# A change to a kernel

A Trainium2 kernel in raw Bass. Each change is traced through the code before it is run; then its result is given, and at the end why.

## The inputs

From the reference program:

~~~python
D_MODEL = 1024
BATCH = 1
SEQ = 256
DEPTH = 1
MEM_LEN = 256
HEAD_DIM = 64
LRU_WIDTH = D_MODEL // 2
LRU_BLOCKS = 8
LRU_BLOCK_W = LRU_WIDTH // LRU_BLOCKS
CONV_W = 4
LRU_C = 8.0
MOBA_HEADS = 4
MOBA_WIDTH = MOBA_HEADS * HEAD_DIM
MOBA_BLOCK = 256
MOBA_TOPK = 3
Q_CHUNK = 128
MEM_HEADS = 4
MEM_WIDTH = MEM_HEADS * HEAD_DIM
MIX_WIDTH = LRU_WIDTH + MOBA_WIDTH + MEM_WIDTH
IN_WIDTH = 2 * LRU_WIDTH + 3 * MOBA_WIDTH + MEM_WIDTH
D_FF = ((8 * D_MODEL // 3 + 127) // 128) * 128
NORM_EPS = 1e-6
DEPTH_2 = 2
CHUNK = 64
Q_BLOCK = 128
EPS = 1e-6
MAX_OFFSET = 4096
HG_HEADS = 4
HG_DK = 128
HG_DV = 128
HG_WIDTH = HG_HEADS * HG_DV
MLA_HEADS = 8
MLA_NOPE = 64
MLA_ROPE = 32
MLA_V = 64
MLA_Q_LORA = 384
MLA_KV_LORA = 256
MLA_DQK = MLA_NOPE + MLA_ROPE
MLA_WIDTH = MLA_HEADS * MLA_V
ROPE_BASE = 10000.0
N_EXPERTS = 16
N_GROUPS = 4
EXPERTS_PER_GROUP = N_EXPERTS // N_GROUPS
TOPK_GROUPS = 1
TOP_K = 2
D_EXPERT = 512
IN_COLS = int(sum(IN_SIZES))
_drawn_inputs = setup_inputs
def setup_inputs(seed=0):
    out = dict(first_inputs(seed))
    for name, value in second_inputs(seed + 1).items():
        if name != "x":
            out[name + "_2"] = value
    return out
def setup_inputs(seed=0):
    import zlib
    import numpy as np
    out = dict(_drawn_inputs(seed))
    spreads = {}
    factors = {'ffn1_norm': 3.167,
     'mix_norm': 4.784,
     'mem_norm': 8.0,
     'lru_a_b': 27.211,
     'lru_x_b': 21.348,
     'moba_q_norm': 6.528,
     'moba_k_norm': 4.124,
     'mem_q_norm': 5.165,
     'mem_k_norm': 8.0,
     'ffn2_norm': 3.191,
     'norm1_g_2': 4.068,
     'hg_lb_logits_2': 4.631,
     'hg_norm_g_2': 29.069,
     'q_norm_g_2': 21.704,
     'kv_norm_g_2': 19.268,
     'final_g_2': 8.724,
     'lru_conv_b': 3.359,
     'norm2_g_2': 8.0,
     'router_bias_2': 8.0}
    for name, (base, spread) in spreads.items():
        noise = np.random.default_rng([zlib.crc32(name.encode()), seed]).standard_normal(out[name].shape)
        drawn = base * np.exp(spread * noise) if base else spread * noise
        out[name] = __import__('jax').numpy.asarray(drawn.astype(out[name].dtype))
    for name, factor in factors.items():
        out[name] = (out[name] * factor).astype(out[name].dtype)
    return out
~~~

## The kernel

This version passes the check below. Parts that the changes do not touch are left out, as marked.

~~~python
from contextlib import ExitStack
import numpy as np
import concourse.bass as bass
from concourse import mybir
F32 = mybir.dt.float32
F32R = mybir.dt.float32r
I32 = mybir.dt.int32
U8 = mybir.dt.uint8
ALU = mybir.AluOpType
ACT = mybir.ActivationFunctionType
AX = mybir.AxisListType
P = 128
SEQ = 256
T = SEQ // P
D = 1024
KC = D // P
EPS = 1e-6
HD = 64
LW = 512
LC = LW // P
LRU_C = 8.0
DFF = 2816
LAYERS = 2
HGH, DK = 4, 128
QL, KVL, ROPE, NOPE, MV = 384, 256, 32, 64, 64
MH = 8
DQK = NOPE + ROPE
# ... lines 28 to 55 left out
def build(nc, a):
    ctx = ExitStack()
    with ctx:
# ... lines 59 to 62 left out
        bank = [ctx.enter_context(nc.psum_tensor(f"bank{i}", [P, 512], F32)) for i in range(8)]
# ... lines 64 to 66 left out
        xn = sb("xn", [P, T, D])
# ... lines 68 to 73 left out
        ident = sb("ident", [P, P])
# ... lines 75 to 83 left out
        stat = sb("stat", [P, 8, 32])
        lbc = sb("lbc", [P, 8, HGH])
        lruc = sb("lruc", [P, 10, LC])
        level_mask = sb("level_mask", [P, 8, P])
        chunk_seg = sb("chunk_seg", [P, HGH * SEQ], U8)
        dist = sb("dist", [P, T, SEQ])
# ... lines 90 to 104 left out
        def view(at, *shape):
            n = int(np.prod(shape))
            assert at + n <= ARENA, (at, shape)
            v = arena[:, at:at + n]
            if len(shape) == 2:
                v = v.rearrange("p (a b) -> p a b", b=shape[1])
            if len(shape) == 3:
                v = v.rearrange("p (a b c) -> p a b c", b=shape[1], c=shape[2])
            if len(shape) == 4:
                v = v.rearrange("p (a b c d) -> p a b c d", b=shape[1], c=shape[2], d=shape[3])
            return v
# ... lines 116 to 123 left out
        hT_lo = rounded("hT_lo", 14336, KC, SEQ)
# ... lines 125 to 129 left out
        abrow = view(17664, LAYERS, P)
        mixT = view(0, KC, SEQ)
# ... lines 132 to 147 stand in the diff
        li = view(22544, LC, SEQ)
        lt = view(2048, LC, SEQ)
        lt2 = view(3072, LC, SEQ)
        gel = view(5120, LC, SEQ)
        lru_w_all = view(24576, 2, LC, P)
# ... lines 153 to 226 left out
        before = view(24096, P)
# ... lines 228 to 244 left out
        two = [b[:, :].rearrange("p (a c) -> p a c", a=2) for b in bank]
# ... lines 246 to 274 left out
        SMALL_IN = 16 * (1 + 3 + 4)
        def col(name, i=0, n=1):
            tile, at, _ = rows[name]
            return pcol[:, tile, at + i:at + i + n]
        stream, place, total = [], {}, 0
# ... lines 280 to 298 left out
        def dense(name, w_in, w_out):
            swiglu_tiles(name, DFF // FB,
                         lambda i, c: cols(w_in, i * (2 * FB) + c * FB, FB),
                         lambda i, c: cols(w_in, i * (2 * FB) + (DFF + c * FB), FB),
                         lambda i, c: rws(w_out, i * (2 * FB) + c * FB, FB // P))
# ... lines 304 to 312 stand in the diff
            w2 = a["w_in_2"][l]
# ... lines 314 to 340 left out
        tiles_used = sem("tiles_used")
        ada_full = [sem(f"ada_full{n}") for n in range(2)]
        block = ctx.enter_context(nc.Block())
        def slot_view(pos, kind):
            w = ring[:, pos % RING, :]
            if kind == 3 * QL:
                return w[:, 0:3 * QL].rearrange("p (k n) -> p k n", k=3)
# ... lines 348 to 354 stand in the diff
            pe=(("gathered", KC), ("pos_turned", 2), ("pos_bc", NE // 2), ("w_psum", NE), ("m_hidT", NE), ("scattered", NE), ("put_round", len(QUARTER))),
# ... lines 356 to 366 left out
            return 6 * WIDE.index(e) + FIRST.index(kind)
# ... lines 368 to 374 stand in the diff
        split_tiles = w_in_tiles + layer_tiles[0] + layer_tiles[1]
        split_no = {name: j for j, name in enumerate(split_tiles)}
        own_hi = [f"w_out{n}.{l}" for l in range(LAYERS) for n in range(2)]
        hi_turn = {name: j % 2 for j, name in enumerate((z for z in split_tiles if z not in own_hi), 1)}
# ... lines 379 to 387 left out
        def _(sp):
            sp.dma_start(x[:, :, :], a["x"][0].rearrange("(t p) d -> p t d", p=P)).then_inc(s["x_in"], 16)
            sp.wait_ge(s["zeroed"], 1)
# ... lines 391 to 405 left out
            for entry in stream:
# ... lines 407 to 410 left out
                if len(entry) == 4:
                    _, gate, up, down = entry
# ... lines 413 to 450 left out
                _, n, gate, up, down = entry
# ... lines 452 to 491 left out
        def _(pool):
            done = [0]
            def link(ins):
                done[0] += 1
                ins.then_inc(s["pool_chain"], 1)
                pool.wait_ge(s["pool_chain"], done[0])
# ... lines 498 to 517 left out
            inv = np.float32(10000.0) ** (-np.arange(16, dtype=np.float32) / np.float32(16))
# ... lines 519 to 578 left out
        def _(act):
            A = act.activation
            def used(name):
                pos = place[name[0]] + name[1] if isinstance(name, tuple) else place[name]
                act.wait_ge(tiles_used, pos + 1)
# ... lines 584 to 613 left out
            def root(run):
                act.wait_ge(s["ms"], run)
                A(stat[:, 2, :], stat[:, 1, :], ACT.Sqrt).then_inc(s["root"], 1)
# ... lines 617 to 654 left out
            def split(name, after=None, halves=(0, 1)):
                pos, j = place[name], split_no[name]
                act.wait_ge(ring_full[pos % RING], 16 * (pos // RING + 1))
                used(after or split_tiles[j - 2])
                for half in halves:
                    c = slice(half * TILE // 2, (half + 1) * TILE // 2)
                    A(mix_hi(name)[:, c], ring[:, pos % RING, c], ACT.Copy).then_inc(s["mix_hi"], 1)
# ... lines 662 to 669 left out
                def split(i, q):
                    act.wait_ge(ring_full[(pos0 + q) % RING], 16 * i + 16 * ((pos0 + q) // RING + 1))
                    if q >= 2:
                        act.wait_ge(tiles_used, RING * i + (pos0 + q - 1))
                    for half in range(2):
                        c = slice(half * TILE // 2, (half + 1) * TILE // 2)
                        A(w_hi[:, q % 2, c], ring[:, (pos0 + q) % RING, c], ACT.Copy).then_inc(s["w_hi"], 1)
                def silu(i, c):
                    p = c % 2
                    act.wait_ge(tiles_used, RING * i + (pos0 + ffn_pos(n, "gate", c) + 1))
# ... lines 680 to 704 left out
            def sparse(l):
# ... lines 706 to 718 left out
                def expert_input(k):
                    act.wait_ge(s["gathered"], KC * l + k + 1)
                    A(xg[:, k, 0:2 * SEQ], IN_BANK[k][:, :], ACT.Identity, scale=modp[:, 1, k:k + 1],
                      bias=modp[:, 0, k:k + 1]).then_inc(s["xg_act"], 1)
# ... lines 723 to 805 left out
            def softmax_exp(event, run, src, dst, rows_, scale):
                act.wait_ge(s[event], run)
                for r in rows_:
                    ins = A(dst[:, r, :], src(r), ACT.Exp, bias=stat[:, 4, r:r + 1], scale=scale,
                            accum_out=stat[:, 5, r:r + 1])
# ... lines 811 to 813 left out
            act.wait_ge(s["zeroed"], 1)
# ... lines 815 to 821 left out
            roots = iter(range(1, 100))
            act.wait_ge(s["x_in"], 16)
            A(xn[:, 0, :], x[:, 0, :], ACT.Square, scale=D ** -0.5, accum_out=stat[:, 0, 0:1]).then_inc(s["sq"], 4)
# ... lines 825 to 833 left out
            act.wait_ge(s["zeroed"], 3)
            A(ccol[:, :], col("c", 0, KC), ACT.Silu).then_inc(s["csilu"], 1)
            n1 = DFF // FB
            ffn("ffn1", n1, 0, lambda: root(mem_root))
            for k in range(KC):
                if k % 2 == 0:
                    act.wait_ge(s["xnT"], 4 + k // 2 + 1)
                ins = A(memT[:, k, :], bank[4 + k // 2][:, (k % 2) * SEQ:(k % 2 + 1) * SEQ], ACT.Copy, scale=col("mem", k))
                if k % 2:
                    ins.then_inc(s["memT"], 1)
            norm()
# ... lines 845 to 908 stand in the diff
            norm()
            turn_parts(4, gain("ffn2"))
            ffn("ffn2", n1, n1)
            for l in range(LAYERS):
# ... lines 913 to 927 left out
                if l == 0:
                    act.wait_ge(s["ada_turned"], 3)
                    A(ada_rows, bank[3][:, :], ACT.Copy).then_inc(s["ada_rows"], 1)
# ... lines 931 to 955 left out
                def gate_out(n, src):
                    used(f"gates{n}.{l}")
                    A(G[:, :, n // 4, (n % 4) * FB:(n % 4 + 1) * FB],
                      src[:, :].rearrange("p (t c) -> p t c", t=T), ACT.Tanh, scale=0.5).then_inc(s["gates"], 1)
# ... lines 960 to 974 left out
                for n, L in enumerate(LEVELS):
# ... lines 976 to 1002 left out
                    elif n < 7:
                        act.wait_ge(s["mla_max"], 3 * l + n - 3)
                        for h in (range(MH), range(4), range(4, MH))[n - 4]:
                            p_, r = (p_first, h) if n == 4 else (p_second, MH + h)
                            ins = A(p_[:, h, :], p_[:, h, :], ACT.Exp, bias=stat[:, 4, r:r + 1],
                                    scale=DQK ** -0.5, accum_out=stat[:, 5, r:r + 1])
# ... lines 1009 to 1052 left out
        def _(pe):
            mm, tr = pe.matmul, pe.transpose
# ... lines 1055 to 1087 left out
            def by_feature(name, out, x_lo, turned=None):
                w = mix_parts(name)
                h_parts = (hT_hi, x_lo)
                order = [(j, k) for j in range(2) for k in range(KC)]
                if turned is not None:
                    order = [(j, k) for k in range(KC) for j in range(2)]
                for j, k in order:
                    if turned is not None and j == 0 and k % 2 == 0:
                        pe.wait_ge(s["hT_lo"], 4 * turned + k // 2 + 1)
                    for m, (wp, hp) in enumerate(PARTS):
                        ins = mm(out[:, j * SEQ:(j + 1) * SEQ], w[wp][:, k, j * P:(j + 1) * P], h_parts[hp][:, k, :],
                                 start=k == 0 and m == 0 and (turned is None or j == 0), stop=k == KC - 1 and m == 2,
                                 skip_group_check=turned is not None)
                ins.then_inc(tiles_used, 1)
            def by_token(name, out, x_lo):
                w = mix_parts(name)
                h_parts = (hT_hi, x_lo)
                for t in range(T):
                    for k in range(KC):
                        for m, (hp, wp) in enumerate(PARTS):
                            ins = mm(out[:, t * FB:(t + 1) * FB], h_parts[hp][:, k, t * P:(t + 1) * P], w[wp][:, k, :],
                                     start=k == 0 and m == 0, stop=k == KC - 1 and m == 2)
                ins.then_inc(tiles_used, 1)
# ... lines 1111 to 1145 left out
            def rows_product(pos, lhs, out, start, stop, i=0, by_quarter=False):
                landed(pos, i)
                w = slot_view(pos, 1024)
                for t, half in QUARTERS:
                    for kk in range(2):
                        ins = mm(out[2 * t + half][:, :], lhs[:, kk, t * P:(t + 1) * P],
                                 w[:, kk, half * 512:(half + 1) * 512],
                                 start=start and kk == 0, stop=stop and kk == 1)
                    if by_quarter and (t, half) != QUARTERS[-1]:
                        ins.then_inc(s["acc_quarter"], 1)
                ins.then_inc(tiles_used, 1)
# ... lines 1157 to 1443 left out
            pe.wait_ge(s["ident"], 1)
# ... lines 1445 to 1459 left out
            mem_product("mem_kv0", bank[1])
            pe.wait_ge(s["x"], 4)
            mem_product("mem_kv1", bank[2])
# ... lines 1463 to 1540 stand in the diff
            ffn("ffn2", n1, n1, 2)
            for l in range(LAYERS):
                run = l + 1
                turn()
                by_feature(f"proj0.{l}", bank[0], hT_lo_l, turned=3 + l)
                by_feature(f"proj1.{l}", bank[1], hT_lo_l)
                if l == 0:
                    ada_sums(1, bank[3])
                by_feature(f"proj6.{l}", bank[2], hT_lo_l)
# ... lines 1550 to 1592 left out
                def mla_scores(part):
                    for h in (range(MH), range(4), range(4, MH))[part]:
                        t, keys = (1, SEQ) if part else (0, P)
# ... lines 1596 to 1697 left out
                for n in range(4):
                    pe.wait_ge(s["mT_dve"], 4 * l + n + 1)
                    rows_parts(f"w_out{n}.{l}", [z[:, 2 * n:2 * n + 2, :] for z in mT_parts], acc, n == 0, n == 3,
                               by_quarter=n == 3)
# ... lines 1702 to 1712 left out
                pe.wait_ge(s["small_loads"], SMALL_IN)
# ... lines 1714 to 1756 left out
        def _(v):
            done = [0]
            def link(ins):
                done[0] += 1
                ins.then_inc(s["dve_chain"], 1)
                v.wait_ge(s["dve_chain"], done[0])
            ts, tt, stt, cp = v.tensor_scalar, v.tensor_tensor, v.scalar_tensor_tensor, v.tensor_copy
            M, AD = ALU.mult, ALU.add
# ... lines 1765 to 1781 stand in the diff
            as_rows = lambda z: z.rearrange("p t (h k q) -> p (t h) q k", h=2, k=4)
            def mean_square(t):
                squares[0] += 1
                roots[0] += 1
                v.wait_ge(s["sq"], 2 * squares[0])
                stt(stat[:, 2, t:t + 1], stat[:, 0, t:t + 1], EPS, stat[:, 1, t:t + 1], AD, AD).then_inc(s["ms"], 1)
            def scale_of(t):
                ms, root, inv, fix = [stat[:, n, t:t + 1] for n in (2, 3, 4, 6)]
                v.wait_ge(s["root"], roots[0])
                link(v.reciprocal(inv, root))
# ... lines 1792 to 1794 left out
                tt(inv, inv, fix, M).then_inc(s["inv"], 1)
                v.wait_ge(s["inv"], invs[0])
                c = slice(0, 512)
                ts(xn[:, t, c], x[:, t, c], inv, None, M).then_inc(s["xn"], 1)
# ... lines 1799 to 1839 left out
            def turn_parts(run, turned, scale, ks=range(KC)):
                for k in ks:
# ... lines 1842 to 1845 left out
                    if k % 2:
                        ins.then_inc(s["hT_lo"], 1)
            def turn_parts_biased(turned, scale, bias):
                for k in range(0, KC, 2):
# ... lines 1850 to 1856 left out
                    ins.then_inc(s["hT_lo"], 1)
            def split(name, halves=(0, 1)):
                pos, j = place[name], split_no[name]
                for half in halves:
                    v.wait_ge(s["mix_hi"], 2 * j + half + 1)
                    c = slice(half * TILE // 2, (half + 1) * TILE // 2)
                    ins = tt(w_lo[:, pos % RING, c], ring[:, pos % RING, c], mix_hi(name)[:, c].bitcast(F32), ALU.subtract)
                if halves[-1]:
                    ins.then_inc(s["mix_lo"], 1)
# ... lines 1866 to 1874 left out
                def split(i, q):
                    for half in range(2):
                        v.wait_ge(s["w_hi"], 2 * RING * i + (2 * (3 * base + q) + half + 1))
                        c = slice(half * TILE // 2, (half + 1) * TILE // 2)
                        slot = (pos0 + q) % RING
                        ins = tt(w_lo[:, slot, c], ring[:, slot, c], w_hi[:, q % 2, c].bitcast(F32), ALU.subtract)
                    ins.then_inc(s["w_lo"], 1)
# ... lines 1882 to 2027 left out
            def add_to_x(scale, whole_done, out=acc, behind_first=lambda half: None):
                for t, half in ((0, 0), (0, 1), (1, 0), (1, 1)):
# ... lines 2030 to 2035 left out
                    stt(xs, out[2 * t + half][:, :], scale, xs, M, AD).then_inc(s["x"], 1)
                    if t == 0:
                        behind_first(half)
            def add_gated_to_x(whole_done):
                for t, half in ((0, 0), (0, 1), (1, 0), (1, 1)):
# ... lines 2041 to 2047 left out
                    tt(x[:, t, c], x[:, t, c], xn[:, t, c], AD).then_inc(s["x"], 1)
            def modulation(l):
# ... lines 2050 to 2054 left out
                stt(modc[:, l, 32:40], modc[:, l, 32:40], 1.0, col("n2", 8 * l, 8), AD, M).then_inc(s["mod"], 1)
                v.wait_ge(s["mod"], l + 1)
            def gate_diag(l, c0):
                tt(diag[:, :, :], ident[:, :].unsqueeze(1).broadcast_to([P, KC, P]),
                   modc[:, l, c0:c0 + KC].unsqueeze(2).broadcast_to([P, KC, P]), M).then_inc(s["diag"], 1)
# ... lines 2060 to 2067 left out
            def rope_angles():
                v.wait_ge(s["patterns"], 2)
                v.wait_ge(s["small_loads"], SMALL_IN)
# ... lines 2071 to 2087 left out
                cp(stat[:, 6, 0:1], stat[:, 7, 0:1]).then_inc(s["small_in"], 1)
# ... lines 2089 to 2092 left out
            v.memset(prow[:, :, :], 0.0).then_inc(s["zeroed"], 1)
            v.memset(lru_w_all[:, :, :, :], 0.0).then_inc(s["zeroed"], 1)
            v.memset(row_pick[:, 0:12], 0.0)
            v.memset(row_pick[:, 12:13], 1.0)
            v.memset(row_pick[:, 13:], 0.0).then_inc(s["zeroed"], 1)
# ... lines 2098 to 2103 left out
            cp(pcol[:, :, :].rearrange("p a b -> p (a b)"), bank[0][:, 0:2 * P])
            cp(abcol[:, :, :].rearrange("p a b -> p (a b)"), bank[1][:, 0:LAYERS * 48]).then_inc(s["pcol"], 1)
            v.wait_ge(s["pcol"], 1)
            turn_parts(1, 0, gain("ffn1"))
            def memory_rows():
                v.wait_ge(s["mem_in"], 16)
                normalise(memx, memn).then_inc(s["xn"], 1)
            n1 = DFF // FB
            ffn("ffn1", n1, 0, (memory_rows,))
# ... lines 2113 to 2125 stand in the diff
            l0, l1 = col("lb", 0, 4), col("lb", 4, 4)
            link(tt(lbc[:, 4, :], l0, l1, ALU.max))
            tt(lbc[:, 0, :], l0, lbc[:, 4, :], ALU.subtract)
# ... lines 2129 to 2137 stand in the diff
            link(tt(lbc[:, 3, :], lbc[:, 3, :], lbc[:, 4, :], M))
            link(tt(lbc[:, 5, :], lbc[:, 2, :], lbc[:, 3, :], AD))
            tt(lbc[:, 0, :], lbc[:, 2, :], lbc[:, 2, :], ALU.subtract)
# ... lines 2141 to 2237 stand in the diff
            add_to_x(1.0, lambda: used("w_out1"), MIX_ACC)
# ... lines 2239 to 2242 left out
            add_to_x(0.5, lambda: v.wait_ge(tiles_used, place["ffn2"] + 3 * n1),
                     behind_first=lambda half: split(layer_tiles[0][0], (half,)))
            scale = DK ** -0.5
            v.wait_ge(s["patterns"], 2)
            for l in range(LAYERS):
# ... lines 2248 to 2362 left out
                for n, L in enumerate(LEVELS):
# ... lines 2364 to 2379 left out
                    if 4 <= n < 7:
                        v.wait_ge(s["mla_s"], 3 * l + n - 3)
                        if n == 4:
                            scores, r0 = p_first, 0
# ... lines 2384 to 2597 left out
~~~

## The check

Each version is built for the chip and then run in the instruction-level simulator with its race detector on. The run must end, and the outputs must be finite and agree with the reference within bounds. A version can fail by a data race, a semaphore race, a deadlock, NaN or inf, wrong values, a read of memory that it has not written, or a refusal by the build. The simulator fills memory that was never written with NaN and refuses most reads of bytes that still belong to an earlier tile. The race detector takes semaphore waits and drains, with what follows from them, as order. Queue order serves between TensorE's matmuls and transposes, except in the row-tile case below; on another engine it does not order a compute instruction's write after an earlier compute instruction's read, whatever the distance. It also counts as data races, when nothing orders them, two engines on one PSUM bank and 32-partition quadrant, reads included; two matmuls from different row tiles of one tiling mode into one bank and quadrant; and two Pool instructions in which different Q7 cores both read or both write the same 16 partitions, the cores being counted from each operand's start partition. A wait on an engine's compute instruction covers its earlier compute instructions. Most reads of SBUF or PSUM bytes last written under another tensor's name are refused, padding included.

## Change 1, to the kernel above

~~~diff
--- before.py
+++ after.py
@@ -132,16 +132,19 @@
         memx = view(19456, T, D)
         memn = view(21504, T, D)
         memT = view(19456, KC, SEQ)
-        qk4 = view(6144, 4, 512)
+        W_IN_ORDER = (0, 1, 7, 4, 5, 6, 2, 3)
         qkT = view(8192, 4, 2, SEQ)
         v2 = view(4096, 2, T, 256)
-        att_p = view(11264, 16, SEQ)
+        att_p = (view(12288, 8, SEQ), view(6144, 8, SEQ))
         moba_pT = view(15872, 1536)
         mem_pT = view(17408, 4, T, SEQ)
-        QK_BANK = (bank[1], bank[2], bank[3], bank[6])
-        S_BANK = ((bank[4], bank[5], bank[7], bank[1]), (bank[2], bank[3], bank[6], bank[4]))
-        PT_BANK = ((bank[5], bank[7], bank[1]), (bank[2], bank[3], bank[6], bank[4]))
-        MIX_ACC = (bank[1], bank[2], bank[3], bank[5])
+        QK_IN = (bank[6], bank[7], bank[5], bank[1])
+        QK_BANK = (bank[6], bank[7], bank[1], bank[5])
+        LRU_BANK = (bank[3], bank[4], bank[1], bank[5])
+        S_BANK = ((bank[3], bank[4], bank[6], bank[7]), (bank[1], bank[5], bank[3], bank[4]))
+        PT_BANK = ((bank[7], bank[2], bank[5]), (bank[1], bank[3], bank[4], bank[6]))
+        PV_BANK = (bank[3], bank[1])
+        MIX_ACC = (bank[4], bank[6], bank[2], bank[7])
         xl = view(19456, LC, SEQ + 4)
         xb = view(20496, LC, SEQ)
         lr = view(21520, LC, SEQ)
@@ -304,9 +307,9 @@
         dense("ffn1", a["ffn1_w_in"][0], a["ffn1_w_out"][0])
         for n in range(2):
             tile(f"mem_kv{n}", cols(a["mem_w_kv"][0], n * FB, FB))
-        for n in range(8):
+        for n in W_IN_ORDER:
             tile(f"w_in{n}", cols(a["w_in"][0], n * FB, FB))
-        for n in (2, 3, 0, 1):
+        for n in (3, 2, 0, 1):
             tile(f"w_out{n}", rws(a["w_out"][0], n * FB, 2))
         dense("ffn2", a["ffn2_w_in"][0], a["ffn2_w_out"][0])
         for l in range(LAYERS):
@@ -348,7 +351,7 @@
             if kind in (512, 1024):
                 return w.rearrange("p (k n) -> p k n", n=kind)
             return w[:, 0:KC * kind].rearrange("p (k n) -> p k n", k=KC)
-        MIX_STEP = dict(lru_xb=1, qkn=2, qk_dve=3, mem_pT_out=4, lru_m2=5, mix_lru=6)
+        MIX_STEP = dict(mem_qkn=1, lru_xb=2, mem_qk=3, moba_qkn=4, moba_qk=5, mem_pT_out=6, lru_m2=7, mix_lru=8)
         SLOT_COUNTS = dict(
             act=(("xg_act", KC // 2), ("moe_hi", 12 * len(WIDE)), ("pick_own", NE - 1),
                  ("wide_in", len(WIDE)), ("narrow_in", len(NARROW)), ("m_silu", NE), ("m_hid_hi", NE), ("ye_hi", NE), ("pos_out", NE // 2)),
@@ -368,7 +371,7 @@
         def ring_tile(buf, pos, kind):
             w = buf[:, pos % buf.shape[1], :]
             return w.rearrange("p (k n) -> p k n", n=kind)
-        w_in_tiles = [f"w_in{n}" for n in range(8)]
+        w_in_tiles = [f"w_in{n}" for n in W_IN_ORDER]
         TAIL = ("br_b0", "br_b1", "w_out0", "br_a0", "br_a1", "w_out1", "w_out2", "w_out3")
         layer_tiles = [[f"proj{n}.{l}" for n in (0, 1, 6, 7, 2, 3, 4, 5)] + [f"misc{n}.{l}" for n in range(3)]
                        + [f"gates{n}.{l}" for n in range(8)] + [f"{name}.{l}" for name in TAIL] for l in range(LAYERS)]
@@ -845,64 +848,81 @@
             split("w_in0", after=("ffn1", 3 * n1 - 2))
             split("w_in1", after=("ffn1", 3 * n1 - 1))
             turn_parts(3, gain("mix"))
+            rows_ = xn[:, :, :].rearrange("p t d -> p (t d)")
+            def square_piece(w, name):
+                used(name)
+                A(rows_[:, w * 512:(w + 1) * 512], QK_IN[w][:, :], ACT.Square).then_inc(s["qk_sq"], 1)
+            def qk_out(w, run):
+                act.wait_ge(s["qkT"], run)
+                A(qkT[:, w], QK_BANK[w][:, :].rearrange("p (a c) -> p a c", a=2), ACT.Identity, scale=col("heads", w))\
+                    .then_inc(s["qk_act"], 1)
+            square_piece(3, "mem_kv0")
             used("mem_kv1")
             A(v2[:, 1], two[2], ACT.Copy).then_inc(s["v_out"], 1)
-            act.wait_ge(s["zeroed"], 4)
-            for n in range(2):
-                split(f"w_in{2 + n}")
-                ins = A(xl[:, 2 * n:2 * n + 2, 3:3 + SEQ], two[3 + n], ACT.Copy)
-            ins.then_inc(s["xl"], 1)
             act.wait_ge(s["small_in"], 2)
             A(lruc[:, 2, :], lruc[:, 1, :], ACT.Exp, scale=-1.0)
             A(lbc[:, 2, :], lbc[:, 0, :], ACT.Exp)
             A(lbc[:, 3, :], lbc[:, 1, :], ACT.Exp).then_inc(s["small_exp"], 1)
-            split("w_in4")
+            act.wait_ge(s["zeroed"], 4)
+            for n, name in enumerate(("w_in7", "w_in4")):
+                split(name)
+                ins = A(xl[:, 2 * n:2 * n + 2, 3:3 + SEQ], two[3 + n], ACT.Copy)
+            ins.then_inc(s["xl"], 1)
             split("w_in5")
+            square_piece(2, "w_in7")
+            root(next(roots))
             split("w_in6")
-            split("w_in7")
-            for n in range(2):
-                ins = A(gel[:, 2 * n:2 * n + 2, :], two[5 + n], ACT.Gelu_apprx_tanh)
-            ins.then_inc(s["xl"], 1)
-            used("w_in6")
-            A(v2[:, 0], two[2], ACT.Copy).then_inc(s["v_out"], 1)
+            square_piece(0, "w_in4")
+            split("w_in2")
+            square_piece(1, "w_in5")
+            qk_out(2, 1)
             root(next(roots))
             act.wait_ge(s["lru_gates"], 1)
-            for c in range(LC):
-                A(lr[:, c, :], bank[2 + c // 2][:, (c % 2) * SEQ:(c % 2 + 1) * SEQ], ACT.Sigmoid, bias=col("ab", c))
-                ins = A(li[:, c, :], bank[4 + c // 2][:, (c % 2) * SEQ:(c % 2 + 1) * SEQ], ACT.Sigmoid, bias=col("xb", c))
+            for g, gate, bias in ((0, lr, "ab"), (1, li, "xb")):
+                for c in range(LC):
+                    ins = A(gate[:, c, :], LRU_BANK[2 * g + c // 2][:, (c % 2) * SEQ:(c % 2 + 1) * SEQ], ACT.Sigmoid, bias=col(bias, c))
             ins.then_inc(s["lru_ri"], 1)
-            act.wait_ge(s["qkT"], 1)
-            for w in range(2):
-                ins = A(qkT[:, w], QK_BANK[w][:, :].rearrange("p (a c) -> p a c", a=2), ACT.Identity, scale=col("heads", w))
-            ins.then_inc(s["qk_act"], 1)
             act.wait_ge(s["lru_ri"], 1)
             for c in range(LC):
                 A(lt[:, c, :], lr[:, c, :], ACT.Tanh, scale=lruc[:, 9, c:c + 1])
+            used("w_in6")
+            A(v2[:, 0], two[2], ACT.Copy).then_inc(s["v_out"], 1)
+            split("w_in3")
+            qk_out(0, 2)
+            act.wait_ge(s["att_max"], 1)
+            for r in range(8):
+                h, t = r // 2, r % 2
+                ins = A(att_p[1][:, r, :], S_BANK[1][2 * t + h % 2][:, (h // 2) * SEQ:(h // 2 + 1) * SEQ], ACT.Exp,
+                        bias=stat[:, 4, 8 + r:9 + r], scale=HD ** -0.5, accum_out=stat[:, 5, 8 + r:9 + r])
+            ins.then_inc(s["att_exp"], 1)
             for c in range(LC):
                 ins = A(lt2[:, c, :], lr[:, c, :], ACT.Exp, scale=lruc[:, 8, c:c + 1])
             ins.then_inc(s["lru_a"], 1)
-            act.wait_ge(s["att_max"], 1)
-            for r in range(8):
-                keys = SEQ if r % 2 else P
-                ins = A(att_p[:, r, 0:keys], att_p[:, r, 0:keys], ACT.Exp, bias=stat[:, 4, r:r + 1], scale=HD ** -0.5,
-                        accum_out=stat[:, 5, r:r + 1])
-            ins.then_inc(s["att_exp"], 1)
-            act.wait_ge(s["att_max"], 2)
-            for r in range(8, 16):
-                h, t = (r - 8) // 2, r % 2
-                ins = A(att_p[:, r, :], S_BANK[1][2 * t + h % 2][:, (h // 2) * SEQ:(h // 2 + 1) * SEQ], ACT.Exp,
-                        bias=stat[:, 4, r:r + 1], scale=HD ** -0.5, accum_out=stat[:, 5, r:r + 1])
-            ins.then_inc(s["att_exp"], 1)
+            for t in range(T):
+                act.wait_ge(s["att_max"], 2 + t)
+                keys = SEQ if t else P
+                for r in range(t, 8, T):
+                    ins = A(att_p[0][:, r, 0:keys], att_p[0][:, r, 0:keys], ACT.Exp, bias=stat[:, 4, r:r + 1], scale=HD ** -0.5,
+                            accum_out=stat[:, 5, r:r + 1])
+                ins.then_inc(s["att_exp"], 1)
+            used("w_in3")
+            for n, gate_bank in enumerate((two[2], two[5])):
+                ins = A(gel[:, 2 * n:2 * n + 2, :], gate_bank, ACT.Gelu_apprx_tanh)
+            ins.then_inc(s["xl"], 1)
             act.wait_ge(s["att_pT"], 1)
+            for h in range(2):
+                ins = A(mem_pT[:, h].rearrange("p a b -> p (a b)"), PT_BANK[1][h][:, :], ACT.Copy)
+            ins.then_inc(s["pT_out"], 1)
+            act.wait_ge(s["att_pT"], 2)
             for n in range(3):
                 ins = A(moba_pT[:, n * 512:(n + 1) * 512], PT_BANK[0][n][:, :], ACT.Copy)
-            ins.then_inc(s["moba_pT_out"], 1)
+            ins.then_inc(s["pT_out"], 1)
             act.wait_ge(s["att_pv"], 1)
-            A(mixT[:, 4:6, :], PT_BANK[0][0][:, :].rearrange("p (a c) -> p a c", a=2), ACT.Copy)
+            A(mixT[:, 6:8, :], PV_BANK[1][:, :].rearrange("p (a c) -> p a c", a=2), ACT.Copy).then_inc(s["mix_heads"], 1)
             act.wait_ge(s["att_pv"], 2)
-            A(mixT[:, 6:8, :], PT_BANK[1][0][:, :].rearrange("p (a c) -> p a c", a=2), ACT.Copy).then_inc(s["mix_heads"], 1)
+            A(mixT[:, 4:6, :], PV_BANK[0][:, :].rearrange("p (a c) -> p a c", a=2), ACT.Copy).then_inc(s["mix_heads"], 1)
             act.wait_ge(s["mix_step_dve"], MIX_STEP["lru_m2"])
-            A(lt[:, :, :], lt[:, :, :], ACT.Sqrt, scale=2.0).then_inc(s["lru_mult"], 1)
+            A(lt[:, :, :], lt[:, :, :], ACT.Sqrt).then_inc(s["lru_mult"], 1)
             act.wait_ge(s["ada_turned"], 1)
             A(ada_rows, bank[0][:, :], ACT.Copy).then_inc(s["ada_rows"], 1)
             ffn_begin("ffn2")
@@ -1463,78 +1483,89 @@
             turn()
             by_feature("w_in0", bank[3], hT_lo, turned=1)
             by_feature("w_in1", bank[4], hT_lo)
-            by_feature("w_in2", bank[5], hT_lo)
-            by_feature("w_in3", bank[6], hT_lo)
-            by_token("w_in4", bank[7], hT_lo)
-            pe.wait_ge(s["qk_in"], 1)
-            by_token("w_in5", bank[1], hT_lo)
-            pe.wait_ge(s["v_out"], 1)
-            by_token("w_in6", bank[2], hT_lo)
-            pe.wait_ge(s["xl"], 1)
-            by_token("w_in7", bank[3], hT_lo)
-            pe.wait_ge(s["small_loads"], SMALL_IN)
-            pe.wait_ge(s["mix_step_dve"], MIX_STEP["lru_xb"])
-            pe.wait_ge(s["xl"], 2)
-            pe.wait_ge(s["v_out"], 2)
-            pe.wait_ge(s["qk_in"], 2)
-            for g in range(2):
-                for c in range(LC):
-                    ins = mm(bank[2 + 2 * g + c // 2][:, (c % 2) * SEQ:(c % 2 + 1) * SEQ], lru_w_all[:, g, c, :],
-                             xb[:, c, :], start=True, stop=True)
-            ins.then_inc(s["lru_gates"], 1)
-            pe.wait_ge(s["mix_step_dve"], MIX_STEP["qkn"])
-            pe.wait_ge(s["lru_ri"], 1)
+            by_token("w_in7", bank[5], hT_lo)
+            by_token("w_in4", bank[6], hT_lo)
+            by_token("w_in5", bank[7], hT_lo)
             rows_ = xn[:, :, :].rearrange("p t d -> p (t d)")
-            for w in range(4):
-                for pair in range(2):
-                    for t in range(T):
-                        ins = tr(QK_BANK[w][:, pair * SEQ + t * P:pair * SEQ + (t + 1) * P],
-                                 rows_[:, w * 512 + t * 256 + pair * P:w * 512 + t * 256 + (pair + 1) * P], ident[:, :])
-            ins.then_inc(s["qkT"], 1)
-            pe.wait_ge(s["qk_act"], 1)
-            pe.wait_ge(s["mix_step_dve"], MIX_STEP["qk_dve"])
-            for att in range(2):
+            def turn_heads(ws):
+                for w in ws:
+                    for pair in range(2):
+                        for t in range(T):
+                            ins = tr(QK_BANK[w][:, pair * SEQ + t * P:pair * SEQ + (t + 1) * P],
+                                     rows_[:, w * 512 + t * 256 + pair * P:w * 512 + t * 256 + (pair + 1) * P], ident[:, :])
+                ins.then_inc(s["qkT"], 1)
+            def scores(att):
                 for t in range(T):
                     keys = P if att == 0 and t == 0 else SEQ
                     for par in range(2):
-                        if att and t and par:
-                            pe.wait_ge(s["att_bank"], 1)
                         for pair in range(2):
                             ins = mm(S_BANK[att][2 * t + par][:, pair * keys:(pair + 1) * keys],
                                      qkT[par * HD:(par + 1) * HD, 2 * att, pair, t * P:(t + 1) * P],
                                      qkT[par * HD:(par + 1) * HD, 2 * att + 1, pair, 0:keys], start=True, stop=True)
                     ins.then_inc(s["att_s"], 1)
+            pe.wait_ge(s["mix_step_dve"], MIX_STEP["mem_qkn"])
+            turn_heads((2, 3))
+            pe.wait_ge(s["xl"], 1)
+            pe.wait_ge(s["small_loads"], SMALL_IN)
+            pe.wait_ge(s["mix_step_dve"], MIX_STEP["lru_xb"])
+            for g in range(2):
+                if g:
+                    pe.wait_ge(s["qk_act"], 1)
+                    pe.wait_ge(s["mix_step_dve"], MIX_STEP["mem_qk"])
+                for c in range(LC):
+                    ins = mm(LRU_BANK[2 * g + c // 2][:, (c % 2) * SEQ:(c % 2 + 1) * SEQ], lru_w_all[:, g, c, :],
+                             xb[:, c, :], start=True, stop=True)
+            ins.then_inc(s["lru_gates"], 1)
+            pe.wait_ge(s["v_out"], 1)
+            by_token("w_in6", bank[2], hT_lo)
+            pe.wait_ge(s["lru_ri"], 1)
+            scores(1)
+            pe.wait_ge(s["mix_step_dve"], MIX_STEP["moba_qkn"])
+            turn_heads((0, 1))
+            pe.wait_ge(s["v_out"], 2)
+            by_feature("w_in2", bank[2], hT_lo)
+            pe.wait_ge(s["qk_act"], 2)
+            pe.wait_ge(s["mix_step_dve"], MIX_STEP["moba_qk"])
+            pe.wait_ge(s["att_exp"], 1)
+            scores(0)
+            by_feature("w_in3", bank[5], hT_lo)
             pe.wait_ge(s["att_p"], 1)
-            for c in range(12):
-                h, (t, kb) = c // 3, ((0, 0), (1, 0), (1, 1))[c % 3]
-                ins = tr(PT_BANK[0][c // 4][:, (c % 4) * P:(c % 4 + 1) * P], att_p[:, 2 * h + t, kb * P:(kb + 1) * P], ident[:, :])
-            ins.then_inc(s["att_pT"], 1)
-            pe.wait_ge(s["att_p"], 2)
+            pe.wait_ge(s["att_bank"], 2)
             for h in range(4):
                 for t in range(T):
                     for kb in range(T):
                         ins = tr(PT_BANK[1][h][:, kb * SEQ + t * P:kb * SEQ + (t + 1) * P],
-                                 att_p[:, 8 + 2 * h + t, kb * P:(kb + 1) * P], ident[:, :])
+                                 att_p[1][:, 2 * h + t, kb * P:(kb + 1) * P], ident[:, :])
             ins.then_inc(s["att_pT"], 1)
-            pe.wait_ge(s["moba_pT_out"], 1)
-            for h in range(4):
-                o = (h % 2) * HD
-                out = PT_BANK[0][0][o:o + HD, (h // 2) * SEQ:(h // 2 + 1) * SEQ]
-                mm(out, v2[:, 0, 0, h * HD:(h + 1) * HD], moba_pT[:, 3 * h * P:(3 * h + 2) * P], start=True, stop=False)
-                ins = mm(out[:, P:SEQ], v2[:, 0, 1, h * HD:(h + 1) * HD], moba_pT[:, (3 * h + 2) * P:(3 * h + 3) * P], start=False, stop=True)
-            ins.then_inc(s["att_pv"], 1)
+            pe.wait_ge(s["att_p"], 2)
+            pe.wait_ge(s["xl"], 2)
+            for c in range(12):
+                h, (t, kb) = c // 3, ((0, 0), (1, 0), (1, 1))[c % 3]
+                ins = tr(PT_BANK[0][c // 4][:, (c % 4) * P:(c % 4 + 1) * P], att_p[0][:, 2 * h + t, kb * P:(kb + 1) * P], ident[:, :])
+            ins.then_inc(s["att_pT"], 1)
+            pe.wait_ge(s["pT_out"], 1)
             pe.wait_ge(s["mix_step_dve"], MIX_STEP["mem_pT_out"])
             for h in range(4):
                 for kb in range(T):
                     o = (h % 2) * HD
-                    ins = mm(PT_BANK[1][0][o:o + HD, (h // 2) * SEQ:(h // 2 + 1) * SEQ],
+                    ins = mm(PV_BANK[1][o:o + HD, (h // 2) * SEQ:(h // 2 + 1) * SEQ],
                              v2[:, 1, kb, h * HD:(h + 1) * HD], mem_pT[:, h, kb, :], start=kb == 0, stop=kb == T - 1)
             ins.then_inc(s["att_pv"], 1)
-            pe.wait_ge(s["mix_heads"], 1)
-            for n in (2, 3, 0, 1):
+            pe.wait_ge(s["pT_out"], 2)
+            for h in range(4):
+                o = (h % 2) * HD
+                out = PV_BANK[0][o:o + HD, (h // 2) * SEQ:(h // 2 + 1) * SEQ]
+                mm(out, v2[:, 0, 0, h * HD:(h + 1) * HD], moba_pT[:, 3 * h * P:(3 * h + 2) * P], start=True, stop=False)
+                ins = mm(out[:, P:SEQ], v2[:, 0, 1, h * HD:(h + 1) * HD], moba_pT[:, (3 * h + 2) * P:(3 * h + 3) * P], start=False, stop=True)
+            ins.then_inc(s["att_pv"], 1)
+            for n in (3, 2, 0, 1):
+                if n == 3:
+                    pe.wait_ge(s["mix_heads"], 1)
+                if n == 2:
+                    pe.wait_ge(s["mix_heads"], 2)
                 if n == 0:
                     pe.wait_ge(s["mix_step_dve"], MIX_STEP["mix_lru"])
-                rows_product(place[f"w_out{n}"], mixT[:, 2 * n:2 * n + 2, :], MIX_ACC, n == 2, n == 1, by_quarter=n == 1)
+                rows_product(place[f"w_out{n}"], mixT[:, 2 * n:2 * n + 2, :], MIX_ACC, n == 3, n == 1, by_quarter=n == 1)
             ada_turn(0, bank[0])
             turn()
             pe.wait_ge(s["mod"], 1)
@@ -1765,17 +1796,18 @@
             def used(name):
                 v.wait_ge(tiles_used, place[name] + 1)
             roots = [0]
-            def inverse_root(n, width, meanwhile=None):
+            def inverse_root(n, width, meanwhile=None, first=0):
+                sums, mean, root, inv, fix = [stat[:, q, first:first + n] for q in (0, 1, 2, 3, 6)]
                 roots[0] += 1
-                ts(stat[:, 1, 0:n], stat[:, 0, 0:n], 1.0 / width, EPS, M, AD).then_inc(s["ms"], 1)
+                ts(mean, sums, 1.0 / width, EPS, M, AD).then_inc(s["ms"], 1)
                 if meanwhile:
                     meanwhile()
                 v.wait_ge(s["root"], roots[0])
-                link(v.reciprocal(stat[:, 3, 0:n], stat[:, 2, 0:n]))
-                link(tt(stat[:, 6, 0:n], stat[:, 3, 0:n], stat[:, 3, 0:n], M))
-                link(tt(stat[:, 6, 0:n], stat[:, 6, 0:n], stat[:, 1, 0:n], M))
-                link(ts(stat[:, 6, 0:n], stat[:, 6, 0:n], -0.5, 1.5, M, AD))
-                link(tt(stat[:, 3, 0:n], stat[:, 3, 0:n], stat[:, 6, 0:n], M))
+                link(v.reciprocal(inv, root))
+                link(tt(fix, inv, inv, M))
+                link(tt(fix, fix, mean, M))
+                link(ts(fix, fix, -0.5, 1.5, M, AD))
+                link(tt(inv, inv, fix, M))
             squares = [0]
             invs = [0]
             by_row = lambda z: z.rearrange("p t (h q k) -> p (t h) q k", h=2, k=4)
@@ -2113,13 +2145,9 @@
             add_to_x(0.5, lambda: v.wait_ge(tiles_used, place["ffn1"] + 3 * n1))
             both_scales()
             split("w_in0")
-            used("mem_kv0")
-            cp(qk4[:, 3, :], bank[1][:, :]).then_inc(s["qk_in"], 1)
             split("w_in1")
             turn_parts(3, 1, gain("mix"))
-            used("mem_kv1")
             v.memset(xl[:, :, 0:3], 0.0).then_inc(s["zeroed"], 1)
-            split("w_in2")
             link(tt(group_sum[:, :], ident[:, 0:NE], ident[:, 32:32 + NE], AD))
             link(tt(group_sum[:, :], group_sum[:, :], ident[:, 64:64 + NE], AD))
             tt(group_sum[:, :], group_sum[:, :], ident[:, 96:96 + NE], AD).then_inc(s["small_in"], 1)
@@ -2129,9 +2157,61 @@
             tt(lbc[:, 1, :], l1, lbc[:, 4, :], ALU.subtract)
             link(ts(lruc[:, 0, :], col("lam", 0, 4), -1.0, None, M))
             tt(lruc[:, 1, :], lruc[:, 0, :], col("lam", 0, 4), ALU.max).then_inc(s["small_in"], 1)
-            split("w_in3")
+            rows_ = xn[:, :, :].rearrange("p t d -> p (t d)")
+            by_head = lambda w: rows_[:, w * 512:(w + 1) * 512].rearrange("p (r c) -> p r c", c=HD)
+            def sum_squares(w, n):
+                v.wait_ge(s["qk_sq"], n)
+                return v.tensor_reduce(stat[:, 0, 8 * w:8 * w + 8], by_head(w), AX.X, AD)
+            def scale_heads(ws):
+                for w in ws:
+                    ins = tt(by_head(w), QK_IN[w][:, :].rearrange("p (r c) -> p r c", c=HD),
+                             stat[:, 3, 8 * w:8 * w + 8].unsqueeze(2).broadcast_to([P, 8, HD]), M)
+                ins.then_inc(s["mix_step_dve"], 1)
+            def qk_out(w, run):
+                v.wait_ge(s["qkT"], run)
+                ts(qkT[:, w].rearrange("p a b -> p (a b)"), QK_BANK[w][:, :], col("heads", w), None, M)\
+                    .then_inc(s["mix_step_dve"], 1)
+            def taps(j):
+                for c in range(LC):
+                    w = col("convw", 4 * j + c)
+                    if j == 0:
+                        ins = ts(xb[:, c, :], xl[:, c, 0:SEQ], w, col("convb", c), M, AD)
+                    else:
+                        ins = stt(xb[:, c, :], xl[:, c, j:j + SEQ], w, xb[:, c, :], M, AD)
+                if j < 3:
+                    link(ins)
+                else:
+                    ins.then_inc(s["mix_step_dve"], 1)
+            sum_squares(3, 1)
+            split("w_in7")
+            v.wait_ge(s["small_exp"], 1)
+            link(ts(lruc[:, 3, :], lruc[:, 2, :], 2.0, None, AD))
+            link(v.reciprocal(lruc[:, 3, :], lruc[:, 3, :]))
+            link(tt(lruc[:, 3, :], lruc[:, 2, :], lruc[:, 3, :], M))
+            link(tt(lruc[:, 4, :], lruc[:, 3, :], lruc[:, 3, :], M))
+            link(ts(lruc[:, 5, :], lruc[:, 4, :], 1.0 / 21, None, M))
+            for n in range(19, 2, -2):
+                link(stt(lruc[:, 5, :], lruc[:, 5, :], 1.0 / n, lruc[:, 4, :], AD, M))
+            link(stt(lruc[:, 6, :], lruc[:, 5, :], 1.0, lruc[:, 3, :], AD, M))
+            link(ts(lruc[:, 7, :], lruc[:, 0, :], 0.0, None, ALU.max))
+            link(stt(lruc[:, 5, :], lruc[:, 6, :], 2.0, lruc[:, 7, :], M, AD))
+            ts(lruc[:, 8, :], lruc[:, 5, :], -LRU_C, None, M)
+            link(ts(lruc[:, 9, :], lruc[:, 5, :], LRU_C, None, M))
             split("w_in4")
-            v.wait_ge(s["small_exp"], 1)
+            v.wait_ge(s["xl"], 1)
+            taps(0)
+            taps(1)
+            split("w_in5")
+            link(sum_squares(2, 2))
+            inverse_root(16, HD, lambda: taps(2), first=16)
+            scale_heads((2, 3))
+            taps(3)
+            split("w_in6")
+            sum_squares(0, 3)
+            qk_out(3, 1)
+            link(sum_squares(1, 4))
+            inverse_root(16, HD, lambda: split("w_in2"))
+            scale_heads((0, 1))
             link(tt(lbc[:, 4, :], lbc[:, 2, :], lbc[:, 3, :], AD))
             link(v.reciprocal(lbc[:, 4, :], lbc[:, 4, :]))
             tt(lbc[:, 2, :], lbc[:, 2, :], lbc[:, 4, :], M)
@@ -2141,97 +2221,58 @@
             link(tt(lbc[:, 1, :], lbc[:, 5, :], lbc[:, 2, :], ALU.subtract))
             for l in range(LAYERS):
                 link(ts(lbc[:, 6 + l, :], lbc[:, l, :], -1.0, 1.0, M, AD))
-            split("w_in5")
-            link(ts(lruc[:, 3, :], lruc[:, 2, :], 2.0, None, AD))
-            link(v.reciprocal(lruc[:, 3, :], lruc[:, 3, :]))
-            link(tt(lruc[:, 3, :], lruc[:, 2, :], lruc[:, 3, :], M))
-            link(tt(lruc[:, 4, :], lruc[:, 3, :], lruc[:, 3, :], M))
-            link(ts(lruc[:, 5, :], lruc[:, 4, :], 1.0 / 21, None, M))
-            split("w_in6")
-            for n in range(19, 2, -2):
-                link(stt(lruc[:, 5, :], lruc[:, 5, :], 1.0 / n, lruc[:, 4, :], AD, M))
-            link(stt(lruc[:, 6, :], lruc[:, 5, :], 1.0, lruc[:, 3, :], AD, M))
-            link(ts(lruc[:, 7, :], lruc[:, 0, :], 0.0, None, ALU.max))
-            link(stt(lruc[:, 5, :], lruc[:, 6, :], 2.0, lruc[:, 7, :], M, AD))
-            ts(lruc[:, 8, :], lruc[:, 5, :], -LRU_C, None, M)
-            link(ts(lruc[:, 9, :], lruc[:, 5, :], LRU_C, None, M))
-            split("w_in7")
-            v.wait_ge(s["xl"], 1)
-            for j in range(4):
-                for c in range(LC):
-                    w = col("convw", 4 * j + c)
-                    if j == 0:
-                        ins = ts(xb[:, c, :], xl[:, c, 0:SEQ], w, col("convb", c), M, AD)
-                    else:
-                        ins = stt(xb[:, c, :], xl[:, c, j:j + SEQ], w, xb[:, c, :], M, AD)
-                if j < 3:
-                    link(ins)
-            ins.then_inc(s["mix_step_dve"], 1)
-            used("w_in4")
-            cp(qk4[:, 0, :], bank[7][:, :])
-            used("w_in5")
-            cp(qk4[:, 1, :], bank[1][:, :])
-            used("w_in7")
-            cp(qk4[:, 2, :], bank[3][:, :]).then_inc(s["qk_in"], 1)
-            v.wait_ge(s["qk_in"], 2)
-            rows_ = xn[:, :, :].rearrange("p t d -> p (t d)")
-            qk_flat = qk4[:, :, :].rearrange("p w c -> p (w c)")
-            link(tt(rows_, qk_flat, qk_flat, M))
-            link(v.tensor_reduce(stat[:, 0, 0:32], rows_.rearrange("p (r c) -> p r c", c=HD), AX.X, AD))
-            inverse_root(32, HD)
-            tt(rows_.rearrange("p (r c) -> p r c", c=HD), qk_flat.rearrange("p (r c) -> p r c", c=HD),
-               stat[:, 3, 0:32].unsqueeze(2).broadcast_to([P, 32, HD]), M).then_inc(s["mix_step_dve"], 1)
-            v.wait_ge(s["qkT"], 1)
-            for w in range(2, 4):
-                ins = ts(qkT[:, w].rearrange("p a b -> p (a b)"), QK_BANK[w][:, :], col("heads", w), None, M)
-            ins.then_inc(s["mix_step_dve"], 1)
             for t in range(T):
                 v.wait_ge(s["att_s"], t + 1)
+                for par in range(2):
+                    for pair in range(2):
+                        r = 8 + 2 * (2 * pair + par) + t
+                        ins = v.tensor_reduce(stat[:, 7, r:r + 1], S_BANK[1][2 * t + par][:, pair * SEQ:(pair + 1) * SEQ], AX.X, ALU.max)
+            link(ins)
+            ts(stat[:, 4, 8:16], stat[:, 7, 8:16], -HD ** -0.5, None, M).then_inc(s["att_max"], 1)
+            qk_out(1, 2)
+            split("w_in3")
+            v.wait_ge(s["att_exp"], 1)
+            link(v.reciprocal(stat[:, 6, 8:16], stat[:, 5, 8:16]))
+            for r in range(8):
+                ins = ts(att_p[1][:, r, :], att_p[1][:, r, :], stat[:, 6, 8 + r:9 + r], None, M)
+            ins.then_inc(s["att_p"], 1)
+            by_t = att_p[0].rearrange("p (h t) c -> p h t c", t=T)
+            neg_top, sums, top, inv_sum = [stat[:, n, 0:8].rearrange("p (h t) -> p h t", t=T) for n in (4, 5, 7, 6)]
+            for t in range(T):
+                v.wait_ge(s["att_s"], 3 + t)
                 keys = SEQ if t else P
                 for h in range(4):
                     slope = 2.0 ** (-8.0 * (h + 1) / 4)
-                    ins = stt(att_p[:, 2 * h + t, 0:keys], dist[:, t, 0:keys], -slope / HD ** -0.5,
+                    ins = stt(by_t[:, h, t, 0:keys], dist[:, t, 0:keys], -slope / HD ** -0.5,
                               S_BANK[0][2 * t + h % 2][:, (h // 2) * keys:(h // 2 + 1) * keys], M, AD)
                 ins.then_inc(s["att_bank"], 1)
-            v.wait_ge(s["att_bank"], 2)
-            by_t = att_p[:, 0:8, :].rearrange("p (h t) c -> p h t c", t=T)
-            top = stat[:, 7, 0:8].rearrange("p (h t) -> p h t", t=T)
-            v.tensor_reduce(top[:, :, 0:1], by_t[:, :, 0, 0:P], AX.X, ALU.max)
-            link(v.tensor_reduce(top[:, :, 1:2], by_t[:, :, 1, :], AX.X, ALU.max))
-            ts(stat[:, 4, 0:8], stat[:, 7, 0:8], -HD ** -0.5, None, M).then_inc(s["att_max"], 1)
-            v.wait_ge(s["att_s"], 4)
+                v.wait_ge(s["att_bank"], t + 1)
+                link(v.tensor_reduce(top[:, :, t:t + 1], by_t[:, :, t, 0:keys], AX.X, ALU.max))
+                ts(neg_top[:, :, t], top[:, :, t], -HD ** -0.5, None, M).then_inc(s["att_max"], 1)
             for t in range(T):
-                for par in range(2):
-                    for pair in range(2):
-                        h = 2 * pair + par
-                        ins = v.tensor_reduce(stat[:, 7, 8 + 2 * h + t:9 + 2 * h + t],
-                                              S_BANK[1][2 * t + par][:, pair * SEQ:(pair + 1) * SEQ], AX.X, ALU.max)
-            link(ins)
-            ts(stat[:, 4, 8:16], stat[:, 7, 8:16], -HD ** -0.5, None, M).then_inc(s["att_max"], 1)
-            for att in range(2):
-                v.wait_ge(s["att_exp"], att + 1)
-                link(v.reciprocal(stat[:, 6, 8 * att:8 * att + 8], stat[:, 5, 8 * att:8 * att + 8]))
-                for r in range(8 * att, 8 * att + 8):
-                    keys = SEQ if r % 2 or att else P
-                    ins = ts(att_p[:, r, 0:keys], att_p[:, r, 0:keys], stat[:, 6, r:r + 1], None, M)
-                ins.then_inc(s["att_p"], 1)
-            v.wait_ge(s["att_pT"], 2)
-            for h in range(4):
+                v.wait_ge(s["att_exp"], 2 + t)
+                keys = SEQ if t else P
+                link(v.reciprocal(inv_sum[:, :, t], sums[:, :, t]))
+                for h in range(4):
+                    ins = ts(by_t[:, h, t, 0:keys], by_t[:, h, t, 0:keys], inv_sum[:, h, t:t + 1], None, M)
+            ins.then_inc(s["att_p"], 1)
+            v.wait_ge(s["att_pT"], 1)
+            for h in range(2, 4):
                 ins = cp(mem_pT[:, h].rearrange("p a b -> p (a b)"), PT_BANK[1][h][:, :])
             ins.then_inc(s["mix_step_dve"], 1)
             v.wait_ge(s["lru_a"], 1)
             sc = small_a[:, :, :].rearrange("p a b -> p (a b)")
             lt_flat = lt[:, :, :].rearrange("p c s -> p (c s)")
-            link(ts(sc, lt_flat, 1.0, None, AD))
-            link(v.reciprocal(sc, sc))
-            link(tt(sc, sc, lt_flat, M))
+            a_flat = lt2[:, :, :].rearrange("p c s -> p (c s)")
+            link(tt(sc, a_flat, a_flat, M))
+            link(stt(sc, sc, 1.0, lt_flat, AD, M))
             ts(lt_flat, sc, 1.0e-30, None, ALU.max).then_inc(s["mix_step_dve"], 1)
             v.wait_ge(s["lru_mult"], 1)
             v.memset(lt[:, :, 0:1], 1.0)
             v.memset(lt2[:, :, 0:1], 0.0)
             link(tt(li[:, :, :], li[:, :, :], xb[:, :, :], M))
             link(tt(li[:, :, :], li[:, :, :], lt[:, :, :], M))
-            link(v.tensor_tensor_scan(lt_flat, lt2[:, :, :].rearrange("p c s -> p (c s)"),
+            link(v.tensor_tensor_scan(lt_flat, a_flat,
                                       li[:, :, :].rearrange("p c s -> p (c s)"), 0.0, M, AD))
             tt(mixT[:, 0:4, :], lt[:, :, :], gel[:, :, :], M).then_inc(s["mix_step_dve"], 1)
             ffn_begin("ffn2", n1)
~~~

### Trace

1. Hunks in order.
   - Views and bank tables: `qk4` goes. `att_p` becomes two 2048-word halves at 12288 and 6144. New tables are `QK_IN`, `QK_BANK`, `LRU_BANK`, `S_BANK`, `PT_BANK`, `PV_BANK`, `MIX_ACC`.
   - Stream: w_in order 0,1,7,4,5,6,2,3; w_out order 3,2,0,1.
   - `MIX_STEP` is renumbered 1 to 8, and `w_in_tiles` follows the new order.
   - ACT: squares from PSUM (`qk_sq`), two roots, `pT_out` in place of `moba_pT_out`, Gelu moved late, Sqrt without scale.
   - PE: memory attention first, and w_in6, w_in2, w_in3 later.
   - DVE: `inverse_root` takes `first`; `qk_in` copies go; conv taps are spread out; softmax per t; new LRU multiplier.

2. Tile order. PE takes 0,1,7,4,5,6,2,3, and so do the ACT and DVE splits, so `split_no` 0..7 matches on all three. ACT `used(split_tiles[j - 2])`: w_in7 (j=2) waits for w_in0, w_in2 (j=6) for w_in5, w_in3 (j=7) for w_in6. The alternating `hi_turn` buffers are therefore free. PE `for n in (3, 2, 0, 1)` equals the w_out stream, and w_out1 stays last for `used("w_out1")`.

3. `mix_step_dve`. DVE increments run: `scale_heads((2, 3))` 1, `taps(3)` 2, `qk_out(3, 1)` 3, `scale_heads((0, 1))` 4, `qk_out(1, 2)` 5, mem_pT copy 6, `lt_flat` max 7, mixT 8. Each equals its name's value in `MIX_STEP`.

4. Removed DVE waits `used("mem_kv0")`, `used("mem_kv1")`: can `v.memset(xl[:, :, 0:3], 0.0)` at 19456 strike memT (19456..21504) while PE reads it? PE issues both mem products before `turn()`. `turn_parts` precedes the memset on DVE and needs the turned banks, whose transposes come after those products. Its waits are in unprinted lines; its operands require them.

5. ACT squares overwrite xn, starting with piece 3 (xn[:, 1, 512:1024]). Could PE's `turn()` still be reading? ACT's `turn_parts(3, ...)` stands just above and consumes all the turned banks, so the transposes have ended. ACT issues pieces 3,2,0,1, and DVE waits `qk_sq` 1,2,3,4 in that order. `scale_heads` then rewrites xn after unlinked reduces: those of pieces 3 and 0 are covered by later `link` waits, pieces 2 and 1 are linked themselves.

6. Two roots. `inverse_root(16, HD, ..., first=16)` and the default use columns 16..31 and 0..15. ACT's `root` reads and writes all 32 columns. DVE's second `mean` write comes after the first root wait, and its links have finished reading row 2. Both engines count two more roots, so `ms` and `root` stay paired. The `meanwhile` `split("w_in2")` needs ACT's w_in2 split, which ACT performs before its second root: no cycle.

7. Banks of the first half. `turn_heads((2, 3))` writes banks 1 and 5 after step 1, when `scale_heads` has read banks 5 and 1. LRU g=0 uses banks 3 and 4 after `xl` 1. For g=1, banks 1 and 5 wait on `qk_act` 1 and step 3, the two evacuations. w_in6 enters bank 2 after `v_out` 1. `scores(1)` uses 1,5,3,4 after `lru_ri` 1. Within each t, the two 64-row tiles (par 0 and 1) have separate banks.

8. Banks of the second half.
   - `turn_heads((0, 1))` uses banks 6,7 after step 4; w_in2 uses bank 2 after `v_out` 2.
   - `scores(0)` uses 3,4,6,7 after `qk_act` 2, step 5 and `att_exp` 1. ACT had read all of `S_BANK[1]` by then, and its `att_max` wait put DVE's reductions earlier.
   - w_in3 enters bank 5, also behind `att_exp` 1.
   - `PT_BANK[1]` = 1,3,4,6 waits `att_bank` 2; `PT_BANK[0]` = 7,2,5 waits `xl` 2, after Gelu read 2 and 5.
   - `PV_BANK` 1 and 3 follow `pT_out` 1. `MIX_ACC` 4,6 follow step 6, and 2,7 follow `pT_out` 2. The Trainium skill's bank-by-quadrant collision rule finds no unordered pair here.

9. Softmax by t. `att_s` 1,2 are memory, 3,4 MoBA. `att_max` 1 releases ACT's first exp; 2 and 3 release `range(0, 8, 2)` and `range(1, 8, 2)`, with `att_exp` 2 and 3 back to DVE. Row r = 2h+t agrees with `"p (h t) c"`. For r=5: h=2, t=1, bank `S_BANK[0][2]`, columns 256..511. ACT on t=0 and DVE on t=1 touch interleaved but separate stat columns and rows.

10. Arena. att_p[1] is 6144..8192, clear of gel (5120..6144) and qkT (8192..10240). att_p[0] ends at 14336, exactly where hT_lo begins, which matters because w_in3 now runs during its writes. moba_pT (15872..17408) overlaps hT_lo, but ACT writes it after `att_pT` 2, issued after w_in3 on PE. Where hT_hi, small_a and the declaration of `qk_sq` and `pT_out` stand is left out; no fault can be based on them.

11. Progress. DVE's w_in3 split needs ACT's, which comes before ACT's `qk_out(0, 2)` and the exp. PE reaches w_in3 after `scores(0)`; DVE's MoBA maxima need only those scores. ACT then waits for w_in3 and runs Gelu, while PE's memory transposes do not need Gelu. No waiting cycle appears.

12. Values. With z = C·softplus·r, lt = tanh z and a = exp(-z). `(a*a + 1) * lt` is 1 - exp(-2z), the same as the old 2·lt/(1+lt), so dropping `scale=2.0` is right. lt2 column 0 is cleared after a is squared, since `lru_mult` is waited first. DVE's read of gel is covered by `lru_mult`, because Gelu precedes Sqrt on ACT.

13. Tail. w_out3 reads mixT 6:8 after `mix_heads` 1, w_out2 reads 4:6 after 2, w_out0 waits step 8. `start` is at n==3, `stop` at n==1. MIX_ACC bank 7 may be a bank the next `turn()` uses, as old bank 5 was; DVE's normalised xn comes after its accumulator reads.

14. Weighing. No printed line yields a race, cycle, wrong number or illegal operand. The riskiest new access is DVE writing att_p[0] while w_in3 is still multiplied; its end at 14336 keeps it off hT_lo, and the other operand's place is unseen. The forecast is a pass, with the unseen placements as the remaining doubt.

Verdict before the run: it passes the check (chance of passing: 77 in 100).

### Result

The version passed the check. It also gave the right result on a Trainium2 chip.

## Why change 1 passed

A near version failed with a data race:

~~~text
RaceCondition: Single-core race (core 0)
WRITE(sb_ring) without proper synchronization with prior op READ(sb_ring) which is PE instruction #1909, but this WRITE is only synchronized with PE instructions through #1904. The current op is SDMA packets on HWDGE queue of SP (qSPDynamicHW) engines 0,1,2,3,4,5,6,7,8,9,10,11,12,13,14,15 (#81 on engine 0).
Prior Instruction I-4289 :  PE Matmult out=[dt.float32@bank2_set:[[512, 128], [1, 512]]] in=[dt.float32@sb_ring_set+2048:[[12288, 128], [1, 512]], dt.float32@sb_arena_set+1152:[[27200, 128], [1, 128]]] start_tensor_calc=False stop_tensor_calc=False tile_size=(128, 128) tile_position=(0, 0) 
[cut]
~~~

From that version to this one:

~~~diff
--- before.py
+++ after.py
@@ -310,5 +310,5 @@
         for n in W_IN_ORDER:
             tile(f"w_in{n}", cols(a["w_in"][0], n * FB, FB))
-        for n in (2, 3, 0, 1):
+        for n in (3, 2, 0, 1):
             tile(f"w_out{n}", rws(a["w_out"][0], n * FB, 2))
         dense("ffn2", a["ffn2_w_in"][0], a["ffn2_w_out"][0])
~~~

The fragile place is the w_out ring order. `rows_product` ends each tile with `ins.then_inc(tiles_used, 1)`: the semaphore counts tiles and does not name them. PE now runs `for n in (3, 2, 0, 1)`, because memory heads reach `mixT[:, 6:8, :]` first. The stream line `for n in (3, 2, 0, 1)` places the tiles in that same order, so each count means the slot next in line has been read.

The near version streamed `(2, 3, 0, 1)`. Finishing w_out3 then raised the count that stood for w_out2, and SP could refill w_out2's slot early. SP's wait is left out; the message shows its effect. The read at arena 1152 = 4·256 + 128 is `mixT` chunk 4, t=1, so w_out2; bank2 is `MIX_ACC[2]`, t=1, half 0. The write was ordered only through #1904. #1909 is five later, where w_out2's third quarter begins if eight w_out3 matmuls end at #1904.

The kernel before the change used `(2, 3, 0, 1)` on both sides. The deciding rule, that consumption must follow stream position, comes from the code; the unsynchronised write comes from the message. This version also gave the right result on the chip.

The trace in hindsight. The forecast was right. Step 2 decided it: "PE `for n in (3, 2, 0, 1)` equals the w_out stream". It did not say what a mismatch would do, namely free a slot still being read, and step 14 named att_p[0] as the riskiest access instead. Step 4 rested on unprinted waits in `turn_parts`, step 10 on the unseen places of hT_hi and small_a, and step 13 guessed at the banks of the next `turn()`. The simulator pass settles those placements and the declarations of `qk_sq` and `pT_out` for the check; the chip run shows only a right result.

To carry over. When a change reorders how an engine consumes tiles of a ring whose slots are freed by a running count, check that the load stream has the same order, because the count does not say which tile was read.
